# A change to a kernel

A Trainium2 kernel in raw Bass. Each change is traced through the code before it is run; then its result is given, and at the end why.

## The inputs

From the reference program:

~~~python
D_MODEL = 1024
BATCH = 1
SEQ = 512
DEPTH = 2
GRID_W = 64
CTX_LEN = 256
MIX_W = D_MODEL
DA_HEAD_DIM = 64
DA_W = MIX_W // 2
DA_HEADS = DA_W // (2 * DA_HEAD_DIM)
FN_W = MIX_W - DA_W
FN_GROUPS = 4
FN_GW = FN_W // FN_GROUPS
Q_BLOCK = 128
ROPE_THETA = 10000.0
ROPE_AXIS_DIM = DA_HEAD_DIM // 2
HY_FILTER_EMB = 33
HY_FILTER_HIDDEN = 64
HY_DECAY_TARGET = 1e-2
HY_FAST_DECAY = 0.3
HY_SLOW_DECAY = 1.5
FFN_HIDDEN = ((8 * D_MODEL // 3 + 127) // 128) * 128
N_MOD = 6
LN_EPS = 1e-5
F32 = jnp.float32
N_MIXERS = 2
N_HEADS = 8
HEAD_DIM = D_MODEL // N_HEADS
CHUNK = 64
N_GROUPS = 4
EXPERTS_PER_GROUP = 8
N_EXPERTS = N_GROUPS * EXPERTS_PER_GROUP
TOP_K = 2
D_EXPERT = D_MODEL // 2
MOE_BLOCK = 128
EPS = 1e-6
_drawn_inputs = setup_inputs
def setup_inputs(seed=0):
    out = dict(first_inputs(seed))
    for name, value in second_inputs(seed + 1).items():
        if name != "x":
            out[name + "_2"] = value
    return out
def setup_inputs(seed=0):
    import zlib
    import numpy as np
    out = dict(_drawn_inputs(seed))
    spreads = {}
    factors = {'ffn_conv_b': 3.782,
     'da_lam_q2': 2.94,
     'da_subln_g': 8.0,
     'hy_conv_b': 3.182,
     'hy_f_b1': 3.11,
     'hy_f_freq': 4.501,
     'ctx_2': 3.297,
     'c_ctx_2': 4.459,
     'onorm_a_2': 3.862}
    for name, (base, spread) in spreads.items():
        noise = np.random.default_rng([zlib.crc32(name.encode()), seed]).standard_normal(out[name].shape)
        drawn = base * np.exp(spread * noise) if base else spread * noise
        out[name] = jnp.asarray(drawn.astype(out[name].dtype))
    for name, factor in factors.items():
        out[name] = (out[name] * factor).astype(out[name].dtype)
    return out
~~~

## The kernel

This version passes the check below. Parts that the changes do not touch are left out, as marked.

~~~python
import math
from contextlib import ExitStack
import numpy as np
import concourse.bass as bass
from concourse import mybir
F32 = mybir.dt.float32
F32R = mybir.dt.float32r
I32 = mybir.dt.int32
U32 = mybir.dt.uint32
ALU = mybir.AluOpType
ACT = mybir.ActivationFunctionType
AX = mybir.AxisListType
# ... lines 13 to 23 left out
HEADS = 4
# ... lines 25 to 31 left out
EXPERTS, GROUPS, PER_GROUP = 32, 4, 8
# ... lines 33 to 111 left out
class Core:
# ... lines 113 to 142 left out
    def view(self, at, *dims):
        n = int(np.prod(dims))
        v = self.columns(at, n)
        if len(dims) == 1:
            return v
        names = "abcde"[:len(dims)]
        return v.rearrange(f"p ({' '.join(names)}) -> p {' '.join(names)}", **dict(zip(names[:-1], dims[:-1])))
    def rounded(self, v):
        return bass.AP(tensor=self.typed[v.tensor.name], offset=v.offset, ap=v.ap)
    def score(self, half):
        return self.ps.rearrange("p b n -> p (b n)")[:, 1024 * half:1024 * half + KEYS]
# ... lines 154 to 196 left out
WORK = ARENA - W0
# ... lines 198 to 233 left out
class Modulation(Stage):
    def __init__(self, core, layer, w, bias, cond, cond_ctx, acc=None, slabs=(0, 12)):
        super().__init__(core)
        self.layer, self.bias, self.w = layer, bias, w
# ... lines 238 to 280 left out
    def finish(self, dve):
# ... lines 282 to 285 left out
        dve.tensor_tensor(out[:, a:b], c.ps[:, 7, a:b], c.pars(self.bias)[:, a:b], ALU.add)
        contexts = len(self.jobs[0]) == 2
        if contexts:
            dve.tensor_tensor(out[:, 48:64], c.ps[:, 7, 48:64], c.pars(self.bias)[:, 0:16], ALU.add)
# ... lines 290 to 301 left out
class Gains(Stage):
    def __init__(self, core, layer, gain, what):
        super().__init__(core)
        self.args = layer, gain, what
    def vector(self, dve):
        layer, gain, what = self.args
        v = self.c.view(ADA0 + 64 * layer + 8 * what, 8)
        dve.tensor_tensor(v, v, self.c.pars(gain), ALU.mult)
class Norm(Stage):
    def __init__(self, core, src, dst, tokens, centre, scale, shift, scratch=None, after=None):
# ... lines 312 to 314 left out
        self.scale, self.shift = scale, shift
        self.after, self.next = after, None
# ... lines 317 to 360 left out
    def vector(self, dve):
        c, t = self.c, self.t
        if self.centre:
            dve.wait_ge(self.pe, self.mean_done)
            for k in range(KD):
                dve.tensor_tensor(self.dst[:, k, :], self.src[:, k, :], c.ps[:, 0, 0:t], ALU.subtract)\
# ... lines 367 to 371 left out
        dve.reciprocal(self.root, self.root)
# ... lines 373 to 386 left out
    def scalar(self, act):
# ... lines 388 to 397 left out
        act.activation(self.root, c.ps[:, self.bank, 0:t], ACT.Sqrt,
                       bias=c.eps(0 if self.centre else 1)).then_inc(self.act, 1)
        for k in range(KD):
            act.wait_ge(self.dve, self.dve_inv + k + 1)
            v = self.dst[:, k, :]
            if self.shift is None:
                ins = act.activation(v, v, ACT.Copy, scale=self.scale(k))
            else:
                ins = act.activation(v, v, ACT.Identity, scale=self.scale(k), bias=self.shift(k))
# ... lines 407 to 414 left out
def low(c, eng, v, v_high):
    return eng.tensor_tensor(c.rounded(v), v, c.rounded(v_high), ALU.subtract)
# ... lines 417 to 537 left out
A_SMALL = W0 + WORK - 64
# ... lines 539 to 542 left out
class AttentionIn(Stage):
# ... lines 544 to 595 left out
                x_high, x, n = (self.hc_high, c.hc, TC) if kind == "kc" else (self.h_high, c.h, T)
                self.parts.ready(pe, u)
                for k in range(KD):
                    if i == 0:
                        self.parts.ready_source(pe, k)
                    if (kind, m) == ("kc", 0):
                        self.parts.ready_source(pe, KD + k)
                    ins = three(c, pe, ps[:, 0:n], self.unit_high(u)[:, k, :], self.unit(u)[:, k, :],
                                x_high[:, k, :], x[:, k, :], k == 0, k == KD - 1)
            ins.then_inc(self.full, 1)
            if (kind, m) in (("q", 3), ("kc", 3), ("v", NTA - 1), ("f", 3)):
                c.used(pe.drain(), self.n[kind[0]])
            if 1 <= i <= 8:
                swap(i - 1)
            if i - 3 in self.BESIDE:
                self.side.tensor_slab(pe, self.BESIDE.index(i - 3))
        for k in (6, 7):
            self.side.tensor_slab(pe, k)
    def gpsimd(self, pool):
        for u in range(1, 16):
            w, w_high = self.unit(u), self.unit_high(u)
            pool.wait_ge(self.parts.made, self.parts.made0 + u + 1)
            low(self.c, pool, w, w_high).then_inc(self.parts.low, 1)
    def scalar(self, act):
        c = self.c
        act.dma_start(c.view(A_ROPE, 2 * T), c.d["rope"]).then_inc(self.table, 16)
        lam_in = c.shared("att_lam_in", 64)[0]
        for i, n in enumerate(("da_lam_q1", "da_lam_k1", "da_lam_q2", "da_lam_k2")):
            act.dma_start(c.view(A_SMALL, 4)[0:64, i:i + 1], c.d[n].rearrange("a (p b) -> (a p) b", b=1)).then_inc(lam_in, 16)
        for u in range(2, 16):
            if u in (4, 8, 12):
                c.arrived(act, self.n["qkfv"[u // 4]])
            if u >= 4:
                act.wait_ge(self.full, self.base + (u - 4 if u < 8 else u) + 1)
            high(c, act, self.unit_high(u), self.unit(u)).then_inc(self.parts.made, 1)
    def vector(self, dve):
        c = self.c
        cos, sin = c.view(A_ROPE, T), c.view(A_ROPE + T, T)
        dve.wait_ge(self.table, 16)
        def rotate(r):
            m = r % 4
            dst = c.view(A_Q + T * m, T) if r < 4 else c.view(A_K + KEYS * m + TC, T)
            tmp = c.view(A_TMP + 512 * (r % 2), T)
            dve.wait_ge(self.swapped, r + 1)
            dve.tensor_tensor(tmp, c.ps[:, 4 + r % 2, :], sin, ALU.mult)
            dve.tensor_tensor(dst, c.view(A_RAW + 512 * (r % 2), T), cos, ALU.mult)
            dve.drain()
            dve.tensor_tensor(dst, dst, tmp, ALU.add)
        for i, (kind, m) in enumerate(self.tiles):
            dve.wait_ge(self.full, self.base + i + 1)
            ps = c.ps[:, i % 4, :]
            if kind in ("q", "k"):
                if i >= 2:
                    dve.drain()
                dve.tensor_copy(c.view(A_RAW + 512 * (i % 2), T), ps).then_inc(self.free, 1)
                dve.drain().then_inc(self.rope_in, 1)
            elif kind == "kc":
                dve.tensor_copy(c.view(A_K + KEYS * m, TC), ps[:, 0:TC]).then_inc(self.free, 1)
            elif kind == "v":
                dve.tensor_copy(c.view(A_V + 512 * m, 512), ps).then_inc(self.free, 1)
            else:
                dve.tensor_copy(c.view(A_F + T * m, T), ps).then_inc(self.free, 1)
            if 1 <= i <= 8:
                rotate(i - 1)
            if i in self.BESIDE:
                self.side.vector_slab(dve, self.BESIDE.index(i))
        self.side.finish(dve)
A_FM = A_UNIT
A_RAW_OUT = HC0
class Attention(Stage):
    TILES = HEADS * NT
    def __init__(self, core):
        super().__init__(core)
        self.lam_in = core.shared("att_lam_in", 0)[0]
        (self.lam_prod, self.lam_sum, self.lam_exp, self.scores, self.negmax, self.exp,
         self.probs, self.turned, self.copied, self.out, self.kept, self.std, self.scaled, self.opened) = (
            core.sem("att_" + n) for n in ("lam_prod", "lam_sum", "lam_exp", "scores", "negmax",
                "exp", "probs", "turned", "copied", "out", "kept", "std", "scaled", "opened"))
        self.tables = core.sem("fm_table")
        self.lam4 = core.view(A_SMALL, 4)
# ... lines 676 to 686 stand in the diff
    def e(self, i, half):
        return self.c.view((A_P, A_P2)[i % 2] + KEYS * half, KEYS)
    def score(self, i, half):
        at = 2 * KEYS * (i % 2) + KEYS * half
        return self.c.ps.rearrange("p b n -> p (b n)")[:, at:at + KEYS]
    def score_pair(self, pe, i, half, wide):
        c = self.c
        h, t = i // NT, i % NT
        q = c.view(A_Q + T * h + P * t, P)[64 * half:64 * half + 64, :]
        k = c.view(A_K + KEYS * h, KEYS)[64 * half:64 * half + 64, :]
        cols = ((slice(512, KEYS), slice(0, 512)), (slice(0, KEYS - 512), slice(KEYS - 512, KEYS)))[half][wide]
        return pe.matmul(self.score(i, half)[:, cols], q, k[:, cols], start=True, stop=True)
    def open_scores(self, pe, i):
        if i >= 2:
            pe.wait_ge(self.exp, i - 1)
        self.score_pair(pe, i, 0, False)
        self.score_pair(pe, i, 1, True).then_inc(self.opened, 1)
    def close_scores(self, pe, i):
        pe.wait_ge(self.opened, i + 1)
        self.score_pair(pe, i, 0, True)
        self.score_pair(pe, i, 1, False).then_inc(self.scores, 1)
    def exponentials(self, act, i):
        act.wait_ge(self.negmax, i + 1)
# ... lines 710 to 734 stand in the diff
        pe.wait_ge(self.lam_prod, 1)
        pe.matmul(c.ps[:, 7, 0:2], c.const("ones")[0:64, :], self.lamp[0:64, :], start=True, stop=True)\
            .then_inc(self.lam_sum, 1)
        self.open_scores(pe, 0)
        self.open_scores(pe, 1)
        self.close_scores(pe, 0)
        self.close_scores(pe, 1)
        pe.wait_ge(self.lam_exp, 1)
        for i in range(self.TILES):
            h, t = i // NT, i % NT
            if i + 2 < self.TILES:
                self.open_scores(pe, i + 2)
            pe.wait_ge(self.probs, i + 1)
            for kt in range(NTA):
                if kt == 4 and i:
                    pe.wait_ge(self.kept, i)
                ins = pe.transpose(c.ps[:, 6 + kt // 4, P * (kt % 4):P * (kt % 4) + P],
                                   self.e(i, 0)[:, P * kt:P * kt + P], c.const("ident"))
            ins.then_inc(self.turned, 1)
            if i + 2 < self.TILES:
                self.close_scores(pe, i + 2)
            pe.wait_ge(self.copied, i + 1)
            for kt in range(NTA):
                ins = pe.matmul(c.ps[:, 7, 256:256 + P], c.view(A_PT + T * kt + P * t, P),
                                c.view(A_V + 512 * kt + P * h, P), start=(kt == 0), stop=(kt == NTA - 1))
            ins.then_inc(self.out, 1)
    def scalar(self, act):
        c = self.c
        act.dma_start(self.cs, c.d["fm_cs"]).then_inc(self.tables, 16)
        act.dma_start(self.l, c.d["fm_l"].rearrange("p (a b t) -> p a b t", a=2, b=NT)).then_inc(self.tables, 16)
        act.wait_ge(self.lam_sum, 1)
        act.activation(self.lame, c.ps[:, 7, 0:2], ACT.Exp).then_inc(self.lam_exp, 1)
        self.exponentials(act, 0)
        pt = c.view(A_PT, NTA, T)
        for i in range(self.TILES):
            t = i % NT
            if i + 1 < self.TILES:
                self.exponentials(act, i + 1)
            act.wait_ge(self.turned, i + 1)
            cols = slice(P * t, P * t + P)
            act.activation(pt[:, 0:4, cols], c.ps[:, 6, :].rearrange("p (k n) -> p k n", k=4), ACT.Copy)
            act.activation(pt[:, 4:6, cols], c.ps[:, 7, 0:256].rearrange("p (k n) -> p k n", k=2), ACT.Copy)
            act.drain().then_inc(self.copied, 1)
            act.wait_ge(self.out, i + 1)
            act.activation(self.raw[:, i, :], c.ps[:, 7, 256:256 + P], ACT.Copy).then_inc(self.kept, 1)
            act.wait_ge(self.kept, i + 1)
            act.activation(c.view(A_TMP, P), self.raw[:, i, :], ACT.Square, accum_out=self.ms[:, i:i + 1])
        act.drain()
        act.activation(self.ms, self.ms, ACT.Sqrt, bias=c.eps(0), scale=1.0 / P).then_inc(self.std, 1)
    def vector(self, dve):
        dve.wait_ge(self.lam_in, 64)
        l4 = self.lam4[0:64, :].rearrange("p (a b) -> p a b", b=2)
# ... lines 787 to 792 stand in the diff
        dve.tensor_scalar(self.lamc, self.lamc, LAM_INIT, None, ALU.add)
# ... lines 794 to 801 stand in the diff
        dve.drain()
        for i in range(self.TILES):
            ins = dve.tensor_scalar(self.raw[:, i, :], self.raw[:, i, :], self.ms[:, i:i + 1], None, ALU.mult)
            if i % NT == NT - 1:
                ins.then_inc(self.scaled, 1)
    def turn(self, pe):
        for h in range(HEADS):
            pe.wait_ge(self.scaled, h + 1)
            for t in range(NT):
                ins = pe.transpose(self.c.ps[:, h, P * t:P * t + P], self.raw[:, NT * h + t, :], self.c.const("ident"))
            ins.then_inc(self.turned, 1)
    def finish(self, dve):
        for h in range(HEADS):
            dve.wait_ge(self.turned, self.TILES + h + 1)
            dve.tensor_scalar(self.c.view(A_MIX + T * h, T), self.c.ps[:, h, :], self.gain, None, ALU.mult)
class FourierMix(Stage):
    def __init__(self, core, attention):
        super().__init__(core)
        self.attention = attention
        self.full, self.free, self.done = (core.sem("fm_" + n) for n in ("full", "free", "done"))
        self.cs, self.l = attention.cs, attention.l
        self.ab = core.view(A_K, NT, 4, 256)
    def tensor(self, pe):
        c = self.c
        pe.wait_ge(self.attention.tables, 32)
        for i in range(16):
            g, t = i // NT, i % NT
            if i >= 4:
                pe.wait_ge(self.free, i - 3)
            pe.matmul(c.ps[:, i % 4, 0:256], c.view(A_F + T * g + P * t, P), self.cs, start=True, stop=True)\
                .then_inc(self.full, 1)
        pe.wait_ge(self.free, 16)
        pe.wait_ge(self.attention.std, 1)
        for g in range(4):
            if g == 2:
                self.attention.turn(pe)
            for t in range(NT):
                for part in range(2):
                    ins = pe.matmul(c.ps[:, 4 + g, :], self.ab[:, t, g, P * part:P * part + P], self.l[:, part, t, :],
                                    start=(t + part == 0), stop=(t == NT - 1 and part == 1))
            ins.then_inc(self.done, 1)
    def vector(self, dve):
        c = self.c
        for i in range(16):
            g, t = i // NT, i % NT
            dve.wait_ge(self.full, i + 1)
            dve.tensor_copy(self.ab[:, t, g, :], c.ps[:, i % 4, 0:256]).then_inc(self.free, 1)
        self.attention.scale(dve)
        for g in range(4):
            if g == 2:
                self.attention.finish(dve)
            dve.wait_ge(self.done, g + 1)
            dve.tensor_copy(c.view(A_MIX + T * (4 + g), T), c.ps[:, 4 + g, :])
F_ACT = W0
F_BUF = F_ACT + NF * T
F_ACC = F_BUF + 4 * T
F_PARTS = F_ACC + 4 * T
def conv3(dve, out, u, w0, w2, n):
    dve.scalar_tensor_tensor(out=out[:, 1:n], in0=u[:, 0:n - 1], scalar=w0, in1=out[:, 1:n],
                             op0=ALU.mult, op1=ALU.add)
    dve.drain()
    return dve.scalar_tensor_tensor(out=out[:, 0:n - 1], in0=u[:, 1:n], scalar=w2, in1=out[:, 0:n - 1],
                                    op0=ALU.mult, op1=ALU.add)
class FfnIn(Stage):
    def __init__(self, core, i, side):
        super().__init__(core)
        self.i, self.side = i, side
        w = core.d["ffn_w_in"][i]
        self.n = []
        self.beside = [[s + 1] for s in range(9)] + [[10, 11], []]
        side.add_slab()
        for s in range(NF // 2):
            self.n.append(core.slab(*[
                ((half * KD * 256, (KD, 256)),
                 w[:, FFN * half + 256 * s:FFN * half + 256 * s + 256].rearrange("(k p) n -> p k n", p=P))
                for half in range(2)]))
            for _ in self.beside[s]:
                side.add_slab()
        self.tiles = [(s, q) for s in range(NF // 2) for q in range(4)]
        self.full, self.full0 = core.shared("tile_full", 2 * NF)
# ... lines 882 to 910 left out
    def scalar(self, act):
# ... lines 912 to 918 left out
        for j, (s, q) in enumerate(self.tiles):
# ... lines 920 to 927 left out
            act.activation(buf, c.ps[:, j % 7, :], ACT.Identity, scale=c.par(f"ffn_conv_w{i}1", m),
                           bias=c.par(f"ffn_conv_b{i}", m)).then_inc(self.centre, 1)
# ... lines 930 to 1026 left out
class HyenaFilter(Stage):
# ... lines 1028 to 1047 left out
        core.hy_norm = core.view(ADA0 + 256 - 16, KD)
# ... lines 1049 to 1071 left out
    def vector(self, dve):
# ... lines 1073 to 1101 left out
        for t in range(NT):
# ... lines 1103 to 1108 left out
            dve.tensor_tensor(self.hb[:, t, :], self.hb[:, t, :], self.hf[:, t, :], ALU.subtract)
# ... lines 1110 to 1112 left out
        dve.reciprocal(c.hy_norm, c.ps[:, 7, 0:KD])
# ... lines 1114 to 1149 left out
class HyenaIn(Stage):
# ... lines 1151 to 1198 left out
    def scalar(self, act):
        c = self.c
        for j, m in enumerate(self.order):
# ... lines 1202 to 1208 left out
            act.activation(self.dst(j), c.ps[:, j % 7, :], ACT.Identity, scale=c.par("hy_conv_w1", m),
                           bias=c.par("hy_conv_b", m)).then_inc(self.centre, 1)
# ... lines 1211 to 1227 left out
class HyenaConv(Stage):
# ... lines 1229 to 1236 left out
        core.mix = self.x0
# ... lines 1238 to 1271 left out
    def vector(self, dve):
# ... lines 1273 to 1278 left out
        for i in range(8):
# ... lines 1280 to 1291 left out
            dve.tensor_tensor(kim, kim, t2, ALU.subtract)
# ... lines 1293 to 1398 left out
class DeltaGates(Stage):
# ... lines 1400 to 1421 left out
    def scalar(self, act):
# ... lines 1423 to 1427 left out
        act.activation(self.alog, self.alog, ACT.Exp)
# ... lines 1429 to 1434 left out
        act.activation(self.t2, self.t2, ACT.Exp, scale=-1.0)
        act.drain()
        act.activation(self.t2, self.t2, ACT.Ln, bias=c.eps(2)).then_inc(self.soft, 1)
# ... lines 1438 to 1455 left out
class DeltaHeads(Stage):
# ... lines 1457 to 1476 left out
        core.mix = v(G_MIX, KD, T)
        self.before = len(core.slabs)
# ... lines 1479 to 1548 left out
    TILES = [(0, False), (1, True), (1, False), (2, True), (2, False), (3, False)]
# ... lines 1550 to 1602 left out
    def project(self, pe, h, i, ks):
        c = self.c
        part, ctx = self.TILES[i]
# ... lines 1606 to 1650 left out
    def evacuate(self, act, h, i):
        c, s = self.c, self.s
        part, ctx = self.TILES[i]
# ... lines 1654 to 1656 left out
        if i < 5:
            act.activation(self.dest(i), c.ps[:, 4 + i % 4, 0:TC if ctx else T], ACT.Copy, scale=self.col(1, part))\
# ... lines 1659 to 1664 left out
    def convolve(self, dve, h, i):
        part, ctx = self.TILES[i]
# ... lines 1667 to 1678 left out
    def roots(self, act, sums, bank, cols):
        act.wait_ge(self.s["sumsq"], sums + 1)
        n = cols.stop - cols.start
        act.activation(self.root[:, cols], self.c.ps[:, bank, 0:n], ACT.Sqrt, bias=self.c.eps(1)).then_inc(self.s["std"], 1)
    def invert(self, dve, std, cols):
        dve.wait_ge(self.s["std"], std + 1)
        dve.reciprocal(self.root[:, cols], self.root[:, cols])
        dve.drain().then_inc(self.s["root"], 1)
    def unit(self, dve, sums, std):
# ... lines 1688 to 1690 left out
        for v, rows, scale in ((self.k, c.pair(6, KEYS), 1.0), (self.q, c.ps[:, 4, :], P ** -0.5)):
            dve.scalar_tensor_tensor(out=v, in0=v, scalar=scale, in1=rows, op0=ALU.mult, op1=ALU.mult)\
# ... lines 1693 to 1815 left out
    def scalar_head(self, act, h, more):
        c, s = self.c, self.s
        self.wait_mixed(act, h, "cols", 1)
        act.activation(self.eg, self.gcum, ACT.Exp).then_inc(s["eg"], 1)
        def decay(l):
            m, rows = self.lane(l, L_M, NTA, P), c.pair(4 * l, KEYS).rearrange("p (t n) -> p t n", n=P)
            self.wait(act, h, "rows", l + 1)
            for t in range(NTA):
                act.activation(m[:, t, :], rows[:, t, :], ACT.Relu, scale=-1.0, bias=self.gcum[:, l, t:t + 1])
            act.drain()
            flat = self.lane(l, L_M, KEYS)
            act.activation(flat, flat, ACT.Exp, scale=-1.0).then_inc(s["flat"], 1)
        def grow(l):
            act.activation(self.lane(l, L_KBG, KEYS), c.pair(4 * l, KEYS), ACT.Exp).then_inc(s["grown"], 1)
# ... lines 1830 to 1994 left out
class Route(Stage):
# ... lines 1996 to 2027 left out
    def scalar(self, act):
# ... lines 2029 to 2032 left out
        act.activation(self.eg, self.eg, ACT.Exp).then_inc(self.gexp, 1)
        act.wait_ge(self.esub, self.base["esub"] + 1)
        act.activation(self.e8, self.e8, ACT.Exp).then_inc(self.eexp, 1)
# ... lines 2036 to 2084 left out
    def vector(self, dve):
# ... lines 2086 to 2100 left out
        def reduce(out, a, op):
            dve.tensor_reduce(out, a, AX.X, op)
# ... lines 2103 to 2117 left out
        dve.tensor_tensor(self.eg, self.lg[:, :, 0:GROUPS], col(mg, GROUPS), ALU.subtract).then_inc(self.gsub, 1)
# ... lines 2119 to 2124 left out
        dve.reciprocal(sg, sg)
# ... lines 2126 to 2132 left out
        for t in range(NT):
            dve.tensor_reduce(le[:, t, :], pick[:, t].rearrange("p g e -> p e g"), AX.X, ALU.add)
        dve.drain()
        reduce(m8, le, ALU.max)
        dve.tensor_tensor(self.e8, le, col(m8, PER_GROUP), ALU.subtract).then_inc(self.esub, 1)
        dve.wait_ge(self.eexp, self.base["eexp"] + 1)
        e1, i1, h1 = first_max(self.e8, PER_GROUP)
        ts(h1, h1, -2.0, None, ALU.mult)
        tt(self.e8, self.e8, h1, ALU.add)
        e2, i2, h2 = first_max(self.e8, PER_GROUP)
        den = new(NT)
        tt(den, e1, e2, ALU.add)
        dve.reciprocal(den, den)
# ... lines 2146 to 2148 left out
        tt(wt[:, :, 0], den, e1, ALU.mult)
        tt(wt[:, :, 1], den, e2, ALU.mult)
# ... lines 2151 to 2168 left out
        tt(part, ends, nb, ALU.subtract)
# ... lines 2170 to 2186 left out
class Experts(Stage):
# ... lines 2188 to 2449 left out
    def vector(self, dve):
# ... lines 2451 to 2460 left out
        def gt(i, o):
            for half in range(2):
                dve.wait_ge(self.gt_high, 4 * i + (2 * o + half + 1))
                hi, lo = (v[:, 4 * half:4 * half + 4, :].rearrange("p k n -> p (k n)") for v in (self.gt_hi, self.gt_lo))
                dve.tensor_tensor(c.rounded(lo), c.ps[:, half, :], c.rounded(hi), ALU.subtract).then_inc(self.gt, 1)
        def ht(i, o):
            dve.wait_ge(self.ht_high, 2 * i + (o + 1))
            hi, lo = (v.rearrange("p k n -> p (k n)") for v in (self.ht_hi, self.ht_lo))
            dve.tensor_tensor(c.rounded(lo), c.ps[:, 4, :], c.rounded(hi), ALU.subtract).then_inc(self.ht, 1)
# ... lines 2470 to 2568 left out
        before = add(Norm(c, c.x, c.h, T, True, g(i, 1), g(i, 0), scratch=Y_HF if i else W0), joined=True)
# ... lines 2570 to 2624 left out
        core = Core(nc, d, stack)
# ... lines 2626 to 2717 left out
~~~

## The check

Each version is built for the chip and then run in the instruction-level simulator with its race detector on. The run must end, and the outputs must be finite and agree with the reference within bounds. A version can fail by a data race, a semaphore race, a deadlock, NaN or inf, wrong values, a read of memory that it has not written, or a refusal by the build. The simulator fills memory that was never written with NaN and refuses most reads of bytes that still belong to an earlier tile.

## Change 1, to the kernel above

~~~diff
--- before.py
+++ after.py
@@ -676,11 +676,11 @@
         self.lamp = core.view(A_SMALL + 4, 2)
         self.lame = core.view(A_SMALL + 6, 2)
         self.lamc = core.view(A_SMALL + 8, 1)
-        self.mx = core.view(A_SMALL + 10, 2)
-        self.nm = core.view(A_SMALL + 12, 2)
-        self.sm = core.view(A_SMALL + 14, 2)
-        self.gain = core.view(A_SMALL + 16, 1)
-        self.ms = core.view(A_SMALL + 20, self.TILES)
+        self.mxs = core.view(A_SMALL + 40, 2, 2)
+        self.nms = core.view(A_SMALL + 12, 2, 2)
+        self.sms = core.view(A_SMALL + 16, 2, 2)
+        self.gain = core.view(A_SMALL + 20, 1)
+        self.ms = core.view(A_SMALL + 22, self.TILES)
         self.raw = core.view(A_RAW_OUT, self.TILES, P)
         self.cs = core.view(A_FM, 256)
         self.l = core.view(A_FM + 256, 2, NT, T)
@@ -710,25 +710,26 @@
         if i >= 2:
             act.wait_ge(self.turned, i - 1)
         for half in range(2):
-            act.activation(self.e(i, half), self.score(i, half), ACT.Exp, bias=self.nm[:, half:half + 1],
-                           scale=64 ** -0.5, accum_out=self.sm[:, half:half + 1])
+            act.activation(self.e(i, half), self.score(i, half), ACT.Exp, bias=self.nms[:, i % 2, half:half + 1],
+                           scale=64 ** -0.5, accum_out=self.sms[:, i % 2, half:half + 1])
         act.drain().then_inc(self.exp, 1)
     def maxima(self, dve, i):
         dve.wait_ge(self.scores, i + 1)
         for half in range(2):
-            dve.tensor_reduce(self.mx[:, half:half + 1], self.score(i, half), AX.X, ALU.max)
+            dve.tensor_reduce(self.mxs[:, i % 2, half:half + 1], self.score(i, half), AX.X, ALU.max)
         dve.drain()
-        dve.tensor_scalar(self.nm, self.mx, -(64 ** -0.5), None, ALU.mult).then_inc(self.negmax, 1)
+        dve.tensor_scalar(self.nms[:, i % 2, :], self.mxs[:, i % 2, :], -(64 ** -0.5), None, ALU.mult).then_inc(self.negmax, 1)
     def probabilities(self, dve, i):
         dve.wait_ge(self.exp, i + 1)
-        dve.reciprocal(self.sm, self.sm)
+        sm = self.sms[:, i % 2, :]
+        dve.reciprocal(sm, sm)
         dve.drain()
-        dve.tensor_tensor(self.sm[:, 1:2], self.sm[:, 1:2], self.lamc, ALU.mult)
+        dve.tensor_tensor(sm[:, 1:2], sm[:, 1:2], self.lamc, ALU.mult)
         e1, e2 = self.e(i, 0), self.e(i, 1)
         dve.drain()
-        dve.tensor_scalar(e2, e2, self.sm[:, 1:2], None, ALU.mult)
+        dve.tensor_scalar(e2, e2, sm[:, 1:2], None, ALU.mult)
         dve.drain()
-        dve.scalar_tensor_tensor(out=e1, in0=e1, scalar=self.sm[:, 0:1], in1=e2, op0=ALU.mult, op1=ALU.subtract)
+        dve.scalar_tensor_tensor(out=e1, in0=e1, scalar=sm[:, 0:1], in1=e2, op0=ALU.mult, op1=ALU.subtract)
         dve.drain().then_inc(self.probs, 1)
     def tensor(self, pe):
         c = self.c
@@ -787,6 +788,7 @@
         dve.tensor_tensor(self.lamp[0:64, :], l4[:, :, 0], l4[:, :, 1], ALU.mult).then_inc(self.lam_prod, 1)
         dve.tensor_scalar(self.gain, self.c.par("da_subln_g"), 1.0 - LAM_INIT, None, ALU.mult)
         self.maxima(dve, 0)
+        self.maxima(dve, 1)
         dve.wait_ge(self.lam_exp, 1)
         dve.tensor_tensor(self.lamc, self.lame[:, 0:1], self.lame[:, 1:2], ALU.subtract)
         dve.drain()
@@ -794,8 +796,8 @@
         dve.drain()
         for i in range(self.TILES):
             self.probabilities(dve, i)
-            if i + 1 < self.TILES:
-                self.maxima(dve, i + 1)
+            if i + 2 < self.TILES:
+                self.maxima(dve, i + 2)
     def scale(self, dve):
         dve.wait_ge(self.std, 1)
         dve.reciprocal(self.ms, self.ms)
~~~

### Trace

1. The diff in order.
   - Hunk 1 moves the small buffers. `mxs` is at A_SMALL+40 (2x2), `nms` at +12 (2x2), `sms` at +16 (2x2), `gain` at +20 and `ms` at +22 (TILES columns).
   - Hunk 2 makes `exponentials`, `maxima` and `probabilities` use slot i % 2 of `nms`, `sms` and `mxs`.
   - Hunk 3 adds `self.maxima(dve, 1)` before the wait on `lam_exp`.
   - Hunk 4 replaces `maxima(i + 1)` by `maxima(i + 2)` after `probabilities(i)`. Semaphores involved are `scores`, `negmax`, `exp`, `probs` and `turned`. PSUM score banks are read earlier than before.

2. Layout. The code has T = 512, P = 128 and NT = 4, so TILES = 16, and KEYS = 256 + 512 = 768. Columns from A_SMALL: lam4 0-3, lamp 4-5, lame 6-7, lamc 8, nms 12-15, sms 16-19, gain 20, ms 22-37, mxs 40-43. None overlap, and `A_SMALL = W0 + WORK - 64` leaves 64 columns, so 43 is inside. Lines 539 to 542 are left out; no printed line other than these uses columns 38 to 63.

3. Shapes. `view(at, 2, 2)` gives "p (a b) -> p a b", and `[:, i % 2, half:half + 1]` is [128, 1]. That suits `bias`, `accum_out` and a reduce output; `[:, i % 2, :]` is [128, 2] on both sides of the `tensor_scalar`. The pointer scalars `sm[:, 1:2]` and `sm[:, 0:1]` stay [128, 1] fp32 in SBUF. All are legal.

4. Does the added `maxima(1)` hang the start? DVE gives `lam_prod` first, then waits for `scores` 1 and 2. PE waits for `lam_prod` 1, issues the lambda matmul, then open 0, open 1, close 0 and close 1. The opens have no `exp` wait below i = 2, and the closes wait only on `opened` 1 and 2, both already issued. PE meets `lam_exp` after that, and ACT supplies `lam_exp` from `lam_sum` alone. DVE therefore gets `scores` 2 without needing anything it has yet to produce.

5. Does the steady loop form a cycle? For i = 0: DVE `probabilities(0)` needs `exp` 1, which needs `negmax` 1, given. PE `open_scores(2)` needs `exp` 1; its transposes need `probs` 1; `close_scores(2)` then raises `scores` to 3, the value `maxima(2)` waits for. In parallel ACT runs `exponentials(1)` on `negmax` 2, already given.
   Middle, i = 7: `maxima(9)` waits for `scores` 10. PE closes tile 9 in its trip 7 after `probs` 8, which DVE gave just before. `open_scores(9)` wants `exp` 8, which `probabilities(7)` already waited for.
   ACT must have served earlier trips: PE's trip 7 follows `copied` 7, and ACT gives that after `exponentials(7)` and `turned` 7. No link points forward.
   Last: `maxima(15)` comes in trip 13, so `negmax` ends at 16, as `exponentials(15)` requires. Trips 14 and 15 need no maximum. The counts agree.

6. The early maximum removes an ordering: `negmax` i + 2 formerly implied `probabilities(i)` had ended, and now `exponentials(i + 1)` may run beside it. Could the two share bytes? `probabilities(i)` touches `e(i, .)` and `sms[i % 2]`; `exponentials(i + 1)` writes the other A_P/A_P2 buffer and the other `sms` slot. For i = 0 these are A_P with slot 0 against A_P2 with slot 1. The double slots cover the overlap.

7. Reuse two tiles later. `exponentials(2)` writes A_P and `sms[0]`; it waits for `turned` 1, set by the transposes of tile 0, which waited for `probs` 1, raised on the drain ending `probabilities(0)`. Thus both the PE reads and the DVE's last scalar read are over. For tile 15 the wait is `turned` 14, covering tile 13. The literal `act.wait_ge(self.turned, i - 1)` is enough.

8. Is `nms[i % 2]` overwritten while ACT reads it? `maxima(2)` writes slot 0 after `probabilities(0)`, which waited for `exp` 1. That increment sits on `act.drain()` after both halves of `exponentials(0)`, and the Trainium skill's PSUM page states a drain waits for the engine to go idle. At i = 13 the write of slot 1 for tile 15 follows `exp` 14. Ordered.

9. DVE's own hazards. Within `maxima`, a `dve.drain()` separates the reduces from the `tensor_scalar`. Between `maxima(0)` and `maxima(1)` there is no drain, but they use mxs 40-41 and 42-43, and nms 12-13 and 14-15. Slot 0 returns only after the drains of `probabilities(0)`. The gain write at 20 touches neither.

10. PSUM. `score` puts even tiles at columns 0-1535, banks 0-2, and odd tiles at 1536-3071, banks 3-5. `maxima(0)` may run while PE does `close_scores(1)`: banks 0-2 against 3-5. `maxima(1)` may run while ACT does `exponentials(0)`: banks 3-5 against 0-2. In the loop, `maxima(i + 2)` reads one set while `exponentials(i + 1)` reads the other.
    Could ACT and DVE meet on one set? ACT's read of tile i + 2 waits for its `negmax`, attached to the `tensor_scalar` after the drain. PE's `open_scores(i + 2)` waits for `exp` i + 1, implying both readers of tile i are finished. Banks 6 and 7 keep their old waits.

11. PE row tiles. Open writes banks 1 and 2 of the set; close writes banks 0 and 1 from the other halves, after `opened`. Bank 1 never takes two row tiles at once, and these lines are unchanged.

12. First use of A_P2 now happens sooner. Tile 1's exponential still follows `scores` 2 through `negmax` 2, and those matmuls follow every AttentionIn matmul on PE, while DVE has done its copies and rotations in order. What A_P2 may alias is left out, but PE and DVE users of the previous stage are still ahead of it.

13. Semaphore meaning. `negmax` is raised only by DVE in tile order, `scores` only by PE, `exp` only by ACT. Running one tile ahead lets a threshold be passed earlier, but never by a different tile's increment standing in for it.

14. Weighing. The riskiest new access is ACT's `accum_out` and e-buffer write for tile i + 1 beside DVE's `probabilities(i)`; the i % 2 slots and `act.wait_ge(self.turned, i - 1)` close it. No fault was found on the printed lines; the forecast is a pass, with the unseen layout constants as the remaining doubt.

Verdict before the run: it passes the check (chance of passing: 93 in 100).

### Result

The version passed the check. It also gave the right result on a Trainium2 chip.

## Why change 1 passed

A near version failed with a data race:

~~~text
RaceCondition: Single-core race (core 0)
WRITE(work) without proper synchronization with prior op READ(work) which is DVE instruction #236, but this WRITE is only synchronized with DVE instructions through #235.
Prior Instruction I-14560 : DVE TensorScalarPtr out=[dt.float32@work_set+24286:[[24338, 128], [1, 2]]] in=[dt.float32@work_set+24284:[[24338, 128], [1, 2]], -0.125] op0=AluOpType.mult reverse0=False op1=AluOpType.bypass reverse1=False apply_transpose=False is_tensor_scalar_addr=False is_scalar_tensor_tensor=False is_tensor_tensor_scan=False negate_second_output=False  update:S[att_negmax]++1
[cut]
~~~

From that version to this one:

~~~diff
--- before.py
+++ after.py
@@ -677,5 +677,5 @@
         self.lame = core.view(A_SMALL + 6, 2)
         self.lamc = core.view(A_SMALL + 8, 1)
-        self.mx = core.view(A_SMALL + 10, 2)
+        self.mxs = core.view(A_SMALL + 40, 2, 2)
         self.nms = core.view(A_SMALL + 12, 2, 2)
         self.sms = core.view(A_SMALL + 16, 2, 2)
@@ -717,7 +717,7 @@
         dve.wait_ge(self.scores, i + 1)
         for half in range(2):
-            dve.tensor_reduce(self.mx[:, half:half + 1], self.score(i, half), AX.X, ALU.max)
+            dve.tensor_reduce(self.mxs[:, i % 2, half:half + 1], self.score(i, half), AX.X, ALU.max)
         dve.drain()
-        dve.tensor_scalar(self.nms[:, i % 2, :], self.mx, -(64 ** -0.5), None, ALU.mult).then_inc(self.negmax, 1)
+        dve.tensor_scalar(self.nms[:, i % 2, :], self.mxs[:, i % 2, :], -(64 ** -0.5), None, ALU.mult).then_inc(self.negmax, 1)
     def probabilities(self, dve, i):
         dve.wait_ge(self.exp, i + 1)
~~~

The change puts `self.maxima(dve, 1)` directly after `self.maxima(dve, 0)`. `maxima` ends in a `tensor_scalar` that reads the maxima, with no drain after it. The next call starts with a `tensor_reduce` that writes maxima; its `scores` wait is met by PE and does not cover the DVE read.

In the near version both calls used one `self.mx`. The message's work set row is 24338 wide, so A_SMALL is 24274; the prior read at +24284 is A_SMALL+10, the old `mx`, and its output at +24286 is slot 0 of `nms`. The printed part of the message does not name the writer. On the printed lines only the reduces of `maxima` write `mx`, and the first one after this read with no drain between is the first reduce of `maxima(1)`. Here `self.mxs[:, i % 2, ...]` gives tile 0 columns 40-41 and tile 1 columns 42-43, so the two instructions share no bytes. A slot comes back two tiles later, and `probabilities` with its drains stands between.

Before the change one `mx` was enough, because `probabilities(i)` separated successive `maxima` calls. The deciding rule is the checker's, shown by the message: a DVE write over bytes an earlier DVE instruction reads can be reported as a race when there is no synchronization between the two. The Vector page measures a same-engine read-after-write without a semaphore, not this write-after-read. The near version on the chip: not run.

The other overlap, ACT one tile ahead, is kept apart by the i % 2 slots of `nms` and `sms` and by `act.wait_ge(self.turned, i - 1)`.

The trace in hindsight. The forecast was right. Step 9 decided it: it saw that no drain stands between `maxima(0)` and `maxima(1)` and closed that on separate columns, which is exactly what the near version lacked. Step 14 ranked ACT's writes beside `probabilities(i)` as riskiest, and steps 6 and 7 close those too. Step 2 rested on left-out lines for columns 38 to 63, and step 12 for what A_P2 may alias; the simulator pass settles both doubts for the checker, and the chip gave the right result.

To carry over. When a helper that was always separated by drained work is now called twice in a row on the Vector engine, check that its last undrained read and the next call's first write use different bytes, scratch buffers included.
